# A change to a kernel

A Trainium2 kernel in raw Bass. Each change is traced through the code before it is run; then its result is given, and at the end why.

## The inputs

From the reference program:

~~~python
D_MODEL = 2048
BATCH = 1
SEQ = 256
DEPTH = 1
HEAD_DIM = 128
ATTN_WIDTH = D_MODEL // 2
N_ATTN_HEADS = ATTN_WIDTH // HEAD_DIM
CONV_WIDTH = D_MODEL - ATTN_WIDTH
CONV_GROUPS = CONV_WIDTH // HEAD_DIM
CONV_KERNEL = 31
ROT_DIM = HEAD_DIM // 4
ROPE_THETA = 500000.0
MOBA_BLOCK = 256
MOBA_TOPK = 3
Q_CHUNK = 32
D_FF = 4 * D_MODEL
FFN_CONV_KERNEL = 3
IN_COLS = 3 * ATTN_WIDTH + 2 * CONV_WIDTH
EPS = 1e-5
kernel_name = "hymba_moba_conformer_convffn"
_drawn_inputs = setup_inputs
def setup_inputs(seed: int = 0) -> dict:
    key = jax.random.key(seed)
    ks = jax.random.split(key, 16)
    f32 = jnp.float32
    nrm = lambda k, shape, s: jax.random.normal(k, shape, f32) * s
    return {
        "x": nrm(ks[0], (BATCH, SEQ, D_MODEL), 1.0),
        "norm_mix_g": 1.0 + nrm(ks[1], (DEPTH, D_MODEL), 0.02),
        "w_in": nrm(ks[2], (DEPTH, D_MODEL, IN_COLS), D_MODEL ** -0.5),
        "attn_out_g": 1.0 + nrm(ks[3], (DEPTH, ATTN_WIDTH), 0.02),
        "conv_dw_w": nrm(ks[4], (DEPTH, CONV_KERNEL, CONV_WIDTH), CONV_KERNEL ** -0.5),
        "conv_dw_b": nrm(ks[5], (DEPTH, CONV_WIDTH), 0.02),
        "conv_ln_g": 1.0 + nrm(ks[6], (DEPTH, CONV_WIDTH), 0.02),
        "conv_ln_b": nrm(ks[7], (DEPTH, CONV_WIDTH), 0.02),
        "w_out": nrm(ks[8], (DEPTH, D_MODEL, D_MODEL), D_MODEL ** -0.5),
        "norm_ffn_g": 1.0 + nrm(ks[9], (DEPTH, D_MODEL), 0.02),
        "w_up": nrm(ks[10], (DEPTH, D_MODEL, 2 * D_FF), D_MODEL ** -0.5),
        "ffn_dw_w": nrm(ks[11], (DEPTH, FFN_CONV_KERNEL, 2 * D_FF), FFN_CONV_KERNEL ** -0.5),
        "ffn_dw_b": nrm(ks[12], (DEPTH, 2 * D_FF), 0.02),
        "w_down": nrm(ks[13], (DEPTH, D_FF, D_MODEL), D_FF ** -0.5),
        "norm_final_g": 1.0 + nrm(ks[14], (D_MODEL,), 0.02),
    }
def setup_inputs(seed=0):
    import zlib
    import numpy as np
    out = dict(_drawn_inputs(seed))
    spreads = {}
    factors = {'attn_out_g': 5.025,
     'conv_dw_b': 3.365,
     'conv_ln_g': 6.344,
     'conv_ln_b': 7.953,
     'norm_ffn_g': 4.559,
     'ffn_dw_b': 4.75,
     'norm_final_g': 2.778}
    for name, (base, spread) in spreads.items():
        noise = np.random.default_rng([zlib.crc32(name.encode()), seed]).standard_normal(out[name].shape)
        drawn = base * np.exp(spread * noise) if base else spread * noise
        out[name] = __import__('jax').numpy.asarray(drawn.astype(out[name].dtype))
    for name, factor in factors.items():
        out[name] = (out[name] * factor).astype(out[name].dtype)
    return out
~~~

## The kernel

This version passes the check below. Parts that the changes do not touch are left out, as marked.

~~~python
import concourse.bass as bass
from concourse import mybir
P = 128
D_MODEL = 2048
SEQ = 256
HEAD = 128
HEADS = 8
ROT = 32
D_FF = 8192
CONV_K = 31
EPS = 1e-5
NEG = -3.0e38
KC = D_MODEL // P
TT = SEQ // P
UNIT = 2048
SLAB = 2 * UNIT
RAWS = 4
HIS = 3
AHEAD = 3
CONV_TILES = 8
C_EARLY = 7
S_V = C_EARLY
S_QK = S_V + 4
S_CLAST = S_QK + HEADS
S_OUT = S_CLAST + 1
S_FFN = S_OUT + 8
GROUPS = 8
GC = D_FF // P // GROUPS
G_SLABS = GC + 4
G_UNITS = 2 * G_SLABS
SLABS = S_FFN + GROUPS * G_SLABS
U_FFN = 2 * S_FFN
# ... lines 33 to 38 stand in the diff
def first_tile(slab):
    return 2 * slab if slab < S_V else 2 * (slab - 4)
def build(nc, x_t, params, rope, final_g, slabs, out):
# ... lines 42 to 49 left out
    HI = RAWS * SLAB * 4
    HX = HI + HIS * UNIT * 4
    MX = HX + KC * 512 * 4
    XT = MX + KC * 512 * 4
    X2 = XT + KC * SEQ * 4
    VV = X2 + TT * D_MODEL * 4
# ... lines 56 to 59 left out
    ONE = IDT + P * 4
# ... lines 61 to 64 left out
    raw = at("raw", 0, [P, RAWS, SLAB])
    w_lo = at("w_lo", 0, [P, RAWS, SLAB], f32r)
    w_hi = at("w_hi", HI, [P, HIS, UNIT], f32r)
    hx = at("hx", HX, [P, KC, 512], f32r)
    mixed = at("mixed", MX, [P, KC, 512], f32r)
    xn = at("xn", MX, [P, KC, SEQ])
    MXB = MX + HEADS * 512 * 4
    odd_taps = at("odd_taps", MXB, [P, SEQ])
    nrm = at("nrm", MXB + 1024, [P, 4, SEQ])
    conv = at("conv", MXB + 8192, [P, CONV_TILES, SEQ])
# ... lines 75 to 81 left out
    attn = at("attn", o + 4608, [P, SEQ])
# ... lines 83 to 85 left out
    swish = at("swish", VV, [P, CONV_TILES, SEQ])
# ... lines 87 to 93 left out
    ones = at("ones", ONE, [P, P])
# ... lines 95 to 105 left out
    negmax, L, ms, rL, t1, t2, r, f = (small[:, 2 * i:2 * i + 2] for i in range(8))
    mhalf = small[:, 16:18]
    eps = small[:, 18:19]
    ssq = small[:, 20:28]
# ... lines 110 to 119 stand in the diff
             "fin_in fin_sq fin_pow fin_ready pad_ready x2_final").split()
    S = {n: nc.alloc_semaphore(n) for n in names}
    slab_loaded = [nc.alloc_semaphore(f"slab_loaded{i}") for i in range(RAWS)]
    x_loaded = [nc.alloc_semaphore(f"x_loaded{i}") for i in range(4)]
    out_stored = [nc.alloc_semaphore(f"out_stored{i}") for i in range(4)]
# ... lines 125 to 131 stand in the diff
        return raw[:, (u // 2) % RAWS, (u % 2) * UNIT:(u % 2 + 1) * UNIT]
    with nc.Block() as block:
        @block.sync
        def _(sp):
            nq = KC // 4
            for q in range(4):
# ... lines 138 to 146 stand in the diff
                    src = slabs[bass.ds(i * RAWS + s, 1), :, :].rearrange("a p n -> p (a n)")
                    sp.wait_ge(S["unit_done"], i * (2 * RAWS) + (2 * s + 2 - 2 * RAWS))
                    sp.dma_start(raw[:, s, :], src).then_inc(slab_loaded[s], 16)
            sp.wait_ge(S["x2t_done"], 2)
            sp.dma_start(g_row[:, :], final_g).then_inc(S["g_loaded"], 16)
            for k in range(4):
                sp.wait_ge(S["x2_final"], k + 1)
                tk, half = k // 2, k % 2
# ... lines 155 to 159 left out
        def _(pool):
            c = [0]
            def link(ins):
                c[0] += 1
                ins.then_inc(S["consts_ready"], 1)
                pool.wait_ge(S["consts_ready"], c[0])
# ... lines 166 to 183 left out
            for h in range(HEADS):
                pool.wait_ge(S["ms_ready"], h + 1)
                nc.gpsimd.tensor_tensor(r, t2, mhalf, ALU.pow).then_inc(S["pow_done"], 1)
            pool.wait_ge(S["fin_sq"], 1)
            nc.gpsimd.tensor_tensor(rs2, rs1, mhalf, ALU.pow).then_inc(S["fin_pow"], 1)
        CONSTS = 11
        @block.scalar
# ... lines 191 to 200 stand in the diff
            def copy_half(t, done, banks=U):
                a.wait_ge(S["unit_done"], done)
                nc.scalar.activation(right_half[:, t % 4, :], banks[t % 4][:, SEQ:], ACT.Copy)\
# ... lines 204 to 209 left out
            def split_x(n):
                for q in range(4):
                    a.wait_ge(S["xn_ready"], KC * n + (q + 1) * nq)
                    nc.scalar.activation(hx[:, q * nq:(q + 1) * nq, 0:SEQ], xn[:, q * nq:(q + 1) * nq, :], ACT.Copy)\
                        .then_inc(S["xhi_ready"], 1)
            def root(n):
                a.wait_ge(S["var_ready"], n + 1)
                nc.scalar.activation(nrm[:, 1, :], nrm[:, 0, :], ACT.Sqrt).then_inc(S["root_ready"], 1)
# ... lines 218 to 227 stand in the diff
            def sigmoid(j):
                a.wait_ge(S["glu_in"], j + 1)
                nc.scalar.activation(sig[:, :], conv[:, j, :], ACT.Sigmoid).then_inc(S["sig_ready"], 1)
            def softmax_exp(h):
                a.wait_ge(S["max_ready"], h + 1)
                nc.scalar.activation(probs[:, 0:P], scores[:, 0:P], ACT.Exp, bias=negmax[:, 0:1],
                                     accum_out=L[:, 0:1])
                nc.scalar.activation(probs[:, P:384], scores[:, P:384], ACT.Exp, bias=negmax[:, 1:2],
                                     accum_out=L[:, 1:2]).then_inc(S["exp_done"], 1)
            def copy_pt(h):
                a.wait_ge(S["pt_done"], h + 1)
                nc.scalar.activation(probs_t[:, :], DB[1][:, 0:384], ACT.Copy).then_inc(S["pt_copied"], 1)
            def square_pv(h):
                a.wait_ge(S["pv_done"], h + 1)
                for i in range(TT):
# ... lines 243 to 264 stand in the diff
            for j in range(C_EARLY):
# ... lines 266 to 275 stand in the diff
                        nc.scalar.activation(v_tok[:, tk, (n // 2) * 512:(n // 2 + 1) * 512],
                                             DB[(n // 2) * 2 + tk][:, :], ACT.Copy).then_inc(S["v_ready"], 1)
# ... lines 278 to 302 stand in the diff
                    copy_half(TILES_IN + 4 * n + k, u + 2, U if n % 2 == 0 else DB)
                if 4 <= n < 7:
                    a.wait_ge(S["res_ready"], 4 * (n + 1))
                    squares(n - 4, n)
            a.wait_ge(S["sq_added"], 7)
            for k in range(4):
                a.wait_ge(S["res_ready"], 4 * 7 + k + 1)
                nc.scalar.activation(sq[:, k, :], x_res[:, 3 * nq + k, :], ACT.Square).then_inc(S["squared"], 1)
            root(2)
            for tk in (1, 0):
                a.wait_ge(S["x2t_done"], 2 - tk)
                for i in range(4):
                    nc.scalar.activation(x2[:, tk, i * 512:(i + 1) * 512], (DB if tk == 0 else U)[i][:, :],
                                         ACT.Copy).then_inc(S["x2_copied"], 1)
                if tk == 1:
                    split_x(1)
            def group(g, last):
                for k in range(G_UNITS):
                    ahead = k + AHEAD
# ... lines 322 to 328 stand in the diff
                            a.wait_ge(S["cv_ready"], g * (2 * GC) + (k + 1))
                            nc.scalar.activation(gate[:, :], cv[:, k % 4, :], ACT.Silu).then_inc(S["gate_ready"], 1)
                        else:
                            a.wait_ge(S["act_ready"], g * GC + (k // 2 + 1))
# ... lines 333 to 337 left out
            for n in range(4):
                for tk in range(TT):
                    a.wait_ge(S["down_freed"], 2 * (4 * (GROUPS - 1) + n) + tk + 1)
                    if 2 * n + tk:
                        a.wait_ge(S["fin_in"], 2 * n + tk)
                    nc.scalar.activation(junk[:, :], x2[:, tk, n * 512:(n + 1) * 512], ACT.Square,
                                         scale=float(D_MODEL) ** -0.5,
                                         accum_out=ssq[:, 4 * tk + n:4 * tk + n + 1]).then_inc(S["fin_in"], 1)
        @block.vector
        def _(v):
            chain = [0]
            def link(ins):
                chain[0] += 1
# ... lines 351 to 357 stand in the diff
                v.wait_ge(S["half_copied"], t + 1 if copied is None else copied)
                return nc.vector.tensor_tensor(out_ap, U[t % 4][:, 0:SEQ], right_half[:, t % 4, :], ALU.add)
            def add_squares(n, q):
# ... lines 361 to 363 left out
            def inverse_root(n, total, width):
                link(nc.vector.tensor_scalar(nrm[:, 0, :], total, 1.0 / width, EPS, ALU.mult, ALU.add))
                v.sem_inc(S["var_ready"], 1)
                v.wait_ge(S["root_ready"], n + 1)
                link(nc.vector.reciprocal(nrm[:, 2, :], nrm[:, 1, :]))
                link(nc.vector.scalar_tensor_tensor(nrm[:, 1, :], nrm[:, 2, :], -0.5, nrm[:, 2, :],
                                                    ALU.mult, ALU.mult))
                link(nc.vector.tensor_tensor(nrm[:, 1, :], nrm[:, 1, :], nrm[:, 0, :], ALU.mult))
                link(nc.vector.scalar_tensor_tensor(nrm[:, 3, :], nrm[:, 1, :], 1.5, nrm[:, 2, :],
                                                    ALU.add, ALU.mult))
            def norm_x(n, gain):
# ... lines 375 to 388 stand in the diff
            v.wait_ge(S["consts_ready"], CONSTS)
            v.wait_ge(S["sq_summed"], 1)
# ... lines 391 to 397 stand in the diff
            def conv_ops(n, tiles=CONV_TILES):
                until = max(taps[0], min(taps[0] + n, tiles * OPS))
                for k in range(taps[0], until):
                    i, j = divmod(k, OPS)
                    if k >= 2:
                        v.wait_ge(S["conv_op"], k - 1)
                    if j == CONV_K:
                        v.wait_ge(S["conv_op"], k)
                        ins = nc.vector.tensor_tensor(conv[:, i, :], conv[:, i, :], odd_taps[:, :], ALU.add)
                    else:
                        acc = odd_taps[:, :] if j % 2 else conv[:, i, :]
                        win, w = glu[:, i, j:j + SEQ], col(C_CW + CONV_K * i + j)
                        if j == 0:
                            v.wait_ge(S["glu_ready"], i + 1)
                            v.wait_ge(S["pad_ready"], 1)
                            ins = nc.vector.tensor_scalar(acc, win, w, col(C_CB + i), ALU.mult, ALU.add)
                        elif j == 1:
                            ins = nc.vector.tensor_scalar(acc, win, w, None, ALU.mult)
                        else:
# ... lines 417 to 422 stand in the diff
                ins = add_halves(conv[:, j, :], t)
                ins.then_inc(S["tile_freed"], 1)
                v.wait_ge(S["tile_freed"], t + 1)
# ... lines 426 to 430 left out
            def attn_mean_square(h):
                v.wait_ge(S["pv_sq"], h + 1)
                link(nc.vector.reciprocal(rL, L))
# ... lines 434 to 445 stand in the diff
                nc.vector.tensor_tensor(rope_tmp[:, :, :], DB[3][0:ROT, :].rearrange("p (a t) -> p a t", a=2),
                                        cs[:, 1:2, :].to_broadcast([ROT, 2, SEQ]), ALU.mult)
                link(nc.vector.tensor_tensor(rows, rows, cs[:, 0:1, :].to_broadcast([ROT, 2, SEQ]), ALU.mult))
                nc.vector.tensor_tensor(rows, rows, rope_tmp[:, :, :], ALU.add).then_inc(S["roped"], 1)
            def row_max(h):
                v.wait_ge(S["scores_done"], h + 1)
# ... lines 452 to 455 left out
                nc.vector.tensor_scalar(negmax, t1, -1.0, None, ALU.mult).then_inc(S["max_ready"], 1)
            def attn_lo(h):
                v.wait_ge(S["ahi_ready"], h + 1)
                nc.vector.scalar_tensor_tensor(mixed[:, h, SEQ:], DB[3][:, 0:SEQ], col(C_ATT + h),
                                               mixed[:, h, 0:SEQ].bitcast(f32), ALU.mult, ALU.subtract)\
                    .then_inc(S["alo_ready"], 1)
            for j in range(C_EARLY):
                u, t = 2 * j, first_tile(j)
# ... lines 464 to 540 stand in the diff
                                            ALU.add).then_inc(S["half_added"], 1)
                for k in range(4):
                    v.wait_ge(S["half_added"], 4 * n + k + 1)
                    nc.vector.tensor_tensor(x_res[:, 4 * (n % 4) + k, :], banks[k][:, 0:SEQ], right_half[:, k, :],
                                            ALU.add).then_inc(S["res_ready"], 1)
# ... lines 546 to 552 stand in the diff
            G_LINKS = GC * 6
            chain_ffn = chain[0]
            def group(g, last):
                at_ = [0]
                def glink(ins):
                    at_[0] += 1
                    ins.then_inc(S["dve_chain"], 1)
# ... lines 560 to 566 stand in the diff
                        u4, c = up[:, k % 4, :], cv[:, k % 4, :]
                        add_halves(u4[:, 2:2 + SEQ], k, g * (2 * GC) + (T_FFN + k + 1))\
                            .then_inc(S["tile_freed"], 1)
                        v.wait_ge(S["tile_freed"], g * (2 * GC) + (T_FREED + k + 1))
# ... lines 571 to 573 left out
                        ins = nc.vector.scalar_tensor_tensor(c, u4[:, 0:SEQ], w(0), c, ALU.mult, ALU.add)
                        ins.then_inc(S["cv_ready"], 1)
                        if side == 1:
                            v.wait_ge(S["cv_ready"], g * (2 * GC) + (k + 1))
# ... lines 578 to 589 stand in the diff
                        n = (k - 2 * GC) // 2
                        v.wait_ge(S["unit_done"], g * G_UNITS + (U_FFN + k + 1))
                        for tk in range(TT):
                            blk = x2[:, tk, n * 512:(n + 1) * 512]
# ... lines 594 to 616 left out
            for k in range(4):
                tk, c = k // 2, (k % 2) * 1024
# ... lines 619 to 622 left out
        def _(pe):
            def mm(dst, lhsT, rhs, start, stop):
                return nc.tensor.matmul(dst, lhsT, rhs, start=start, stop=stop)
# ... lines 626 to 636 stand in the diff
                    between()
                pe.wait_ge(S["lo_ready"], ready)
# ... lines 639 to 656 stand in the diff
                    for i, c in enumerate(chunks):
                        xh = src[:, c, tk * P:(tk + 1) * P]
                        last = mm(banks[tk][:, :], xh, lo[:, i, :], False, final and i == len(chunks) - 1)
                last.then_inc(S["unit_done"], 1)
            def sum_squares(n):
                parts = [sq_sum[:, q, :] for q in range(4 if n == 0 else 3)]
                parts += [sq[:, k, :] for k in range(4 if n == 1 else 0)]
                for q, part in enumerate(parts):
                    if q < 3 or n == 0:
# ... lines 666 to 672 stand in the diff
            def rope_mm(h):
                pe.wait_ge(S["tile_freed"], first_tile(S_QK + h) + 2)
                if h >= 2:
                    pe.wait_ge(S["alo_ready"], h - 1)
                mm(DB[3][0:ROT, :], rotm[:, :], qk[0:ROT, h % 2, :, :].rearrange("p a t -> p (a t)"), True, True)\
                    .then_inc(S["rope_done"], 1)
            def scores_mm(h):
                pe.wait_ge(S["roped"], h + 1)
# ... lines 681 to 683 left out
            def probs_transpose(h):
                pe.wait_ge(S["exp_done"], h + 1)
                for b in range(3):
                    last = nc.tensor.transpose(DB[1][:, b * P:(b + 1) * P], probs[:, b * P:(b + 1) * P],
# ... lines 688 to 695 left out
            def attn_transpose(h):
                pe.wait_ge(S["an_ready"], 2 * (h + 1))
                for i in range(TT):
                    last = nc.tensor.transpose(DB[3][:, i * P:(i + 1) * P], attn[:, i * P:(i + 1) * P],
# ... lines 700 to 718 left out
                            pv_mm(h)
            for j in range(C_EARLY):
# ... lines 721 to 729 stand in the diff
            pair(S_CLAST, HEADS - 1)
            for n in range(8):
                for i in range(2):
                    u = 2 * (S_OUT + n) + i
                    hi = hi_unit(u).rearrange("p (k d e) -> p k d e", d=4, e=P)
                    lo = lo_unit(u).rearrange("p (k d e) -> p k d e", d=4, e=P)
                    c0 = (n // 4) * 8 + 4 * i
# ... lines 737 to 749 stand in the diff
                                pe.wait_ge(S["tile_freed"], TILES_IN - 3 + k)
                            elif n == 1:
                                pe.wait_ge(S["alo_ready"], HEADS)
                            else:
                                pe.wait_ge(S["res_ready"], 4 * (n - 2) + k + 1)
# ... lines 755 to 761 stand in the diff
                                      i == 1 and c == 3)
# ... lines 763 to 780 stand in the diff
                                               x_res[:, d, tk * P:(tk + 1) * P], ident[:, :])
# ... lines 782 to 798 stand in the diff
                        if n == 0:
                            pe.wait_ge(S["x2_copied"], 8)
# ... lines 801 to 804 left out
                    for i in range(2):
                        k = 2 * GC + 2 * n + i
                        need = None
                        if n == 0:
# ... lines 809 to 815 stand in the diff
def kernel(x, norm_mix_g, w_in, attn_out_g, conv_dw_w, conv_dw_b, conv_ln_g, conv_ln_b, w_out, norm_ffn_g,
           w_up, ffn_dw_w, ffn_dw_b, w_down, norm_final_g):
# ... lines 818 to 822 left out
    slabs = np.empty((SLABS, P, SLAB), np.float32)
# ... lines 824 to 851 left out
    half = ROT // 2
# ... lines 853 to 863 left out
~~~

## The check

Each version is built for the chip and then run in the instruction-level simulator with its race detector on. The run must end, and the outputs must be finite and agree with the reference within bounds. A version can fail by a data race, a semaphore race, a deadlock, NaN or inf, wrong values, a read of memory that it has not written, or a refusal by the build. The simulator fills memory that was never written with NaN and refuses most reads of bytes that still belong to an earlier tile. The race detector takes semaphore waits and drains, with what follows from them, as order. Queue order serves between TensorE's matmuls and transposes, except in the row-tile case below; on another engine it does not order a compute instruction's write after an earlier compute instruction's read, whatever the distance. It also counts as data races, when nothing orders them, two engines on one PSUM bank and 32-partition quadrant, reads included; two matmuls from different row tiles of one tiling mode into one bank and quadrant; and two Pool instructions in which different Q7 cores both read or both write the same 16 partitions, the cores being counted from each operand's start partition. A wait on an engine's compute instruction covers its earlier compute instructions. Most reads of SBUF or PSUM bytes last written under another tensor's name are refused, padding included.

## Change 1, to the kernel above

~~~diff
--- before.py
+++ after.py
@@ -33,6 +33,10 @@
 OUT_TILES = 2 * KC
 TILES_IN = 2 * CONV_TILES + 2 * HEADS
 T_FFN = TILES_IN + OUT_TILES
+V_UNITS = 8
+H_FFN = U_FFN - V_UNITS
+def split_index(u):
+    return u if u < 2 * S_V else u - V_UNITS
 C_MIX, C_FFN, C_ATT, C_CB, C_LG, C_LB, C_CW = 0, 16, 32, 40, 48, 56, 64
 C_FW = C_CW + CONV_TILES * CONV_K
 C_END = C_FW + 4 * 2 * (D_FF // P)
@@ -110,10 +114,10 @@
     rs1, rs2 = small[:, 28:30], small[:, 30:32]
     bank = [nc.alloc_psum_tensor(f"bank{i}", [P, 512], f32) for i in range(8)]
     U, DB = bank[:4], bank[4:]
-    names = ("x_loaded consts_loaded g_loaded out_stored consts_ready hi_ready hi_used lo_ready unit_done "
+    names = ("first_unit consts_loaded g_loaded out_stored consts_ready hi_ready hi_used lo_ready unit_done "
              "half_copied half_added tile_freed squared sq_added sq_summed var_ready root_ready rstd_ready xn_ready "
              "xhi_ready xlo_ready dve_chain glu_in sig_ready glu_ready conv_op v_ready "
-             "qk_ready roped rope_done scores_done max_ready exp_done pt_done pt_copied pv_done pv_sq ms_ready "
+             "qk_ready roped rope_done scores_done max_ready exp_done pt_done pt_copied pv_done pv_sq ms_ready factor_ready "
              "pow_done an_ready at_done ahi_ready alo_ready mean_done centered csq_done cvar_done y_ready "
              "swish_ready chi_ready clo_ready res_ready x2t_done x2_copied "
              "cv_ready gate_ready act_ready act_hi act_lo down_freed "
@@ -125,7 +129,7 @@
     def col(c, n=1):
         return par[:, c:c + n]
     def hi_unit(u):
-        return w_hi[:, u % HIS, :]
+        return w_hi[:, split_index(u) % HIS, :]
     def lo_unit(u):
         return w_lo[:, (u // 2) % RAWS, (u % 2) * UNIT:(u % 2 + 1) * UNIT]
     def raw_unit(u):
@@ -138,9 +142,11 @@
                 sp.dma_start(x_res[:, q * nq:(q + 1) * nq, :], x_t[:, q * nq:(q + 1) * nq, :])\
                     .then_inc(x_loaded[q], 16)
             sp.dma_start(par[:, :], params).then_inc(S["consts_loaded"], 16)
-            for s in range(RAWS):
+            sp.dma_start(raw[:, 0, :UNIT], slabs[0, :, :UNIT]).then_inc(S["first_unit"], 16)
+            sp.dma_start(raw[:, 0, UNIT:], slabs[0, :, UNIT:]).then_inc(slab_loaded[0], 16)
+            for s in range(1, RAWS):
                 sp.dma_start(raw[:, s, :], slabs[s, :, :]).then_inc(slab_loaded[s], 16)
-                if s == 0:
+                if s == 1:
                     sp.dma_start(cs[:, :, :], rope).then_inc(S["consts_loaded"], 16)
             with sp.Fori(1, SLABS // RAWS) as i:
                 for s in range(RAWS):
@@ -191,10 +197,14 @@
         def _(a):
             nq = KC // 4
             def split_hi(u, slab_count=None, before=None):
+                n = split_index(u)
                 if slab_count is None:
-                    slab_count, before = 16 * ((u // 2) // RAWS + 1), u - HIS + 1
-                a.wait_ge(slab_loaded[(u // 2) % RAWS], slab_count)
-                if u >= HIS:
+                    slab_count, before = 16 * ((u // 2) // RAWS + 1), n - HIS + 1
+                if u == 0:
+                    a.wait_ge(S["first_unit"], 16)
+                else:
+                    a.wait_ge(slab_loaded[(u // 2) % RAWS], slab_count)
+                if n >= HIS:
                     a.wait_ge(S["hi_used"], before)
                     a.wait_ge(S["lo_ready"], before)
                 nc.scalar.activation(hi_unit(u), raw_unit(u), ACT.Copy).then_inc(S["hi_ready"], 1)
@@ -218,10 +228,8 @@
             for q in range(4):
                 a.wait_ge(x_loaded[q], 16)
                 squares(q, q)
-            for u in range(AHEAD):
-                if u == 0:
-                    split_hi(0)
             root(0)
+            split_hi(0)
             split_x(0)
             for u in range(1, AHEAD):
                 split_hi(u)
@@ -243,22 +251,31 @@
                     last = nc.scalar.activation(probs[:, i * P:(i + 1) * P], DB[2][:, i * P:(i + 1) * P], ACT.Square,
                                                 scale=float(HEAD) ** -0.5, accum_out=ms[:, i:i + 1])
                 last.then_inc(S["pv_sq"], 1)
+            def attn_scale(h):
+                a.wait_ge(S["factor_ready"], h + 1)
+                for i in range(TT):
+                    nc.scalar.activation(attn[:, i * P:(i + 1) * P], DB[2][:, i * P:(i + 1) * P], ACT.Copy,
+                                         scale=f[:, i:i + 1]).then_inc(S["an_ready"], 1)
             def attn_hi(h):
                 a.wait_ge(S["at_done"], h + 1)
                 nc.scalar.activation(mixed[:, h, 0:SEQ], DB[3][:, 0:SEQ], ACT.Copy, scale=col(C_ATT + h))\
                     .then_inc(S["ahi_ready"], 1)
             def pair(s, h, j=None):
                 u, t = 2 * s, first_tile(s)
-                split_hi(u + AHEAD)
+                if s >= S_V or u + AHEAD < 2 * S_V:
+                    split_hi(u + AHEAD)
                 copy_half(t, u + 1)
                 if j is not None:
                     sigmoid(j)
                 if h is not None:
+                    if h >= 1:
+                        attn_scale(h - 1)
                     softmax_exp(h)
                     copy_pt(h)
                 if h is not None and h >= 1:
                     attn_hi(h - 1)
-                split_hi(u + 1 + AHEAD)
+                if s >= S_V or u + 1 + AHEAD < 2 * S_V:
+                    split_hi(u + 1 + AHEAD)
                 copy_half(t + 1, u + 2)
                 if h is not None:
                     square_pv(h)
@@ -266,10 +283,10 @@
                 pair(j, None, j - 1 if j >= 1 else None)
             for n in range(4):
                 u = 2 * (S_V + n)
-                split_hi(u + AHEAD)
                 if n == 0:
                     sigmoid(C_EARLY - 1)
-                split_hi(u + 1 + AHEAD)
+                for ahead in {0: (), 1: (), 2: (0,), 3: (1, 2)}[n]:
+                    split_hi(2 * S_QK + ahead)
                 if n % 2 == 1:
                     a.wait_ge(S["unit_done"], u + 2)
                     for tk in range(TT):
@@ -278,25 +295,34 @@
             for h in range(HEADS):
                 pair(S_QK + h, h - 1 if h >= 1 else None)
             pair(S_CLAST, HEADS - 1)
+            def swish_half(i):
+                a.wait_ge(S["y_ready"], i + 1)
+                for c in range(4 * i, 4 * i + 4):
+                    nc.scalar.activation(swish[:, c, :], conv[:, c, :], ACT.Silu, scale=col(C_LG + c),
+                                         bias=col(C_LB + c)).then_inc(S["swish_ready"], 1)
+                a.wait_ge(S["swish_ready"], 4 * (i + 1))
+                if i == 0:
+                    a.wait_ge(S["y_ready"], 2)
+                nc.scalar.activation(mixed[:, HEADS + 4 * i:HEADS + 4 * i + 4, 0:SEQ],
+                                     swish[:, 4 * i:4 * i + 4, :], ACT.Copy).then_inc(S["chi_ready"], 1)
             for n in range(8):
                 u = 2 * (S_OUT + n)
                 split_hi(u + AHEAD)
                 if n == 0:
+                    attn_scale(HEADS - 1)
                     attn_hi(HEADS - 1)
                     sigmoid(CONV_TILES - 1)
+                if n == 3:
+                    swish_half(1)
+                split_hi(u + 1 + AHEAD)
+                if n == 1:
+                    for i in range(2):
+                        a.wait_ge(S["centered"], i + 1)
+                        nc.scalar.activation(swish[:, 4 * i:4 * i + 4, :], conv[:, 4 * i:4 * i + 4, :],
+                                             ACT.Square).then_inc(S["csq_done"], 1)
                 if n == 2:
                     root(1)
-                    a.wait_ge(S["y_ready"], 1)
-                    for i in range(CONV_TILES):
-                        nc.scalar.activation(swish[:, i, :], conv[:, i, :], ACT.Silu, scale=col(C_LG + i),
-                                             bias=col(C_LB + i)).then_inc(S["swish_ready"], 1)
-                    a.wait_ge(S["swish_ready"], CONV_TILES)
-                    nc.scalar.activation(mixed[:, HEADS:, 0:SEQ], swish[:, :, :], ACT.Copy)\
-                        .then_inc(S["chi_ready"], 1)
-                split_hi(u + 1 + AHEAD)
-                if n == 1:
-                    a.wait_ge(S["centered"], 1)
-                    nc.scalar.activation(swish[:, :, :], conv[:, :, :], ACT.Square).then_inc(S["csq_done"], 1)
+                    swish_half(0)
                 for k in range(4):
                     if n >= 1:
                         a.wait_ge(S["res_ready"], 4 * (n - 1) + k + 1)
@@ -322,7 +348,7 @@
                     if not (last and ahead >= G_UNITS):
                         split_hi(U_FFN + ahead,
                                  g * (16 * G_SLABS // RAWS) + 16 * (S_FFN // RAWS + ahead // 2 // RAWS + 1),
-                                 g * G_UNITS + (U_FFN + ahead - HIS + 1))
+                                 g * G_UNITS + (H_FFN + ahead - HIS + 1))
                     if k < 2 * GC:
                         copy_half(k, g * G_UNITS + (U_FFN + k + 1))
                         if k % 2 == 0:
@@ -351,7 +377,7 @@
                 ins.then_inc(S["dve_chain"], 1)
                 v.wait_ge(S["dve_chain"], chain[0])
             def split_lo(u, ready=None):
-                v.wait_ge(S["hi_ready"], u + 1 if ready is None else ready)
+                v.wait_ge(S["hi_ready"], split_index(u) + 1 if ready is None else ready)
                 nc.vector.tensor_tensor(lo_unit(u), raw_unit(u), hi_unit(u).bitcast(f32), ALU.subtract)\
                     .then_inc(S["lo_ready"], 1)
             def add_halves(out_ap, t, copied=None):
@@ -375,14 +401,13 @@
                 for c in range(KC):
                     nc.vector.scalar_tensor_tensor(xn[:, c, :], x_res[:, c, :], col(gain + c), nrm[:, 3, :],
                                                    ALU.mult, ALU.mult).then_inc(S["xn_ready"], 1)
-                    if c % 4 == 3 and c > 4:
-                        lo_x(n, c // 4 - 1)
-                lo_x(n, 3)
-            def lo_x(n, q):
-                v.wait_ge(S["xhi_ready"], 4 * n + q + 1)
-                nc.vector.tensor_tensor(hx[:, 4 * q:4 * q + 4, SEQ:], xn[:, 4 * q:4 * q + 4, :],
-                                        hx[:, 4 * q:4 * q + 4, 0:SEQ].bitcast(f32), ALU.subtract)\
-                    .then_inc(S["xlo_ready"], 1)
+                if n == 0:
+                    split_lo(0)
+                for q in range(4):
+                    v.wait_ge(S["xhi_ready"], 4 * n + q + 1)
+                    nc.vector.tensor_tensor(hx[:, 4 * q:4 * q + 4, SEQ:], xn[:, 4 * q:4 * q + 4, :],
+                                            hx[:, 4 * q:4 * q + 4, 0:SEQ].bitcast(f32), ALU.subtract)\
+                        .then_inc(S["xlo_ready"], 1)
             for q in range(4):
                 add_squares(q, q)
             v.wait_ge(S["consts_loaded"], 32)
@@ -391,7 +416,7 @@
             inverse_root(0, DB[0][:, 0:SEQ], D_MODEL)
             norm_x(0, C_MIX)
             nc.vector.memset(glu[:, :, 0:CONV_K - 1], 0.0).then_inc(S["pad_ready"], 1)
-            for u in range(AHEAD):
+            for u in range(1, AHEAD):
                 split_lo(u)
             taps = [0]
             OPS = CONV_K + 1
@@ -417,6 +442,8 @@
                             ins = nc.vector.scalar_tensor_tensor(acc, win, w, acc, ALU.mult, ALU.add)
                     ins.then_inc(S["conv_op"], 1)
                 taps[0] = until
+            CONV_QK = 7
+            CONV_V = 24
             def glu_value(j, t):
                 add_halves(glu[:, j, CONV_K - 1:], t).then_inc(S["tile_freed"], 1)
             def glu_gate_in(j, t):
@@ -434,12 +461,9 @@
                 link(nc.vector.tensor_tensor(t1, rL, rL, ALU.mult))
                 link(nc.vector.tensor_tensor(t1, t1, ms, ALU.mult))
                 nc.vector.tensor_scalar(t2, t1, EPS, None, ALU.add).then_inc(S["ms_ready"], 1)
-            def attn_scale(h):
+            def attn_factor(h):
                 v.wait_ge(S["pow_done"], h + 1)
-                link(nc.vector.tensor_tensor(f, rL, r, ALU.mult))
-                for i in range(TT):
-                    nc.vector.tensor_scalar(attn[:, i * P:(i + 1) * P], DB[2][:, i * P:(i + 1) * P],
-                                            f[:, i:i + 1], None, ALU.mult).then_inc(S["an_ready"], 1)
+                nc.vector.tensor_tensor(f, rL, r, ALU.mult).then_inc(S["factor_ready"], 1)
             def rope_rows(h):
                 rows = qk[0:ROT, h % 2, :, :]
                 v.wait_ge(S["rope_done"], h + 1)
@@ -464,77 +488,82 @@
                 glu_value(j, t)
                 if j >= 1:
                     glu_gate(j - 1)
-                split_lo(u + AHEAD)
+                if u + AHEAD < 2 * S_V:
+                    split_lo(u + AHEAD)
                 conv_ops(6, j)
                 glu_gate_in(j, t + 1)
-                split_lo(u + 1 + AHEAD)
+                if u + 1 + AHEAD < 2 * S_V:
+                    split_lo(u + 1 + AHEAD)
                 conv_ops(7, j)
             for n in range(4):
                 u = 2 * (S_V + n)
-                split_lo(u + AHEAD)
                 if n == 0:
                     glu_gate(C_EARLY - 1)
-                conv_ops(8, C_EARLY)
-                split_lo(u + 1 + AHEAD)
-                conv_ops(8, C_EARLY)
+                conv_ops(CONV_V, C_EARLY)
+                for ahead in {0: (), 1: (), 2: (0,), 3: (1, 2)}[n]:
+                    split_lo(2 * S_QK + ahead)
             for h in range(HEADS + 1):
                 s = S_QK + h
                 u, t = 2 * s, first_tile(s)
-                conv_ops(2, C_EARLY)
                 if h >= 2:
                     attn_mean_square(h - 2)
                 if h >= 1:
                     rope_rows(h - 1)
+                if h >= 2:
+                    attn_factor(h - 2)
                 if h < HEADS:
                     add_halves(qk[:, h % 2, 0, :], t).then_inc(S["tile_freed"], 1)
                 else:
                     glu_value(CONV_TILES - 1, t)
                 if h >= 1:
                     row_max(h - 1)
-                if h >= 2:
-                    attn_scale(h - 2)
                 split_lo(u + AHEAD)
-                conv_ops(5, C_EARLY)
+                conv_ops(CONV_QK, C_EARLY)
                 if h >= 2:
                     attn_lo(h - 2)
                 split_lo(u + 1 + AHEAD)
-                conv_ops(5, C_EARLY)
                 if h < HEADS:
                     add_halves(qk[:, h % 2, 1, :], t + 1).then_inc(S["tile_freed"], 1)
                 else:
                     glu_gate_in(CONV_TILES - 1, t + 1)
+                    conv_ops(CONV_TILES * OPS, C_EARLY)
+            def by_rows(op, row, done):
+                for i in range(2):
+                    half = conv[:, 4 * i:4 * i + 4, :]
+                    nc.vector.tensor_tensor(half, half, row.to_broadcast([P, 4, SEQ]), op).then_inc(S[done], 1)
+            def swish_lo(i):
+                c = slice(HEADS + 4 * i, HEADS + 4 * i + 4)
+                v.wait_ge(S["chi_ready"], i + 1)
+                nc.vector.tensor_tensor(mixed[:, c, SEQ:], swish[:, 4 * i:4 * i + 4, :],
+                                        mixed[:, c, 0:SEQ].bitcast(f32), ALU.subtract)\
+                    .then_inc(S["clo_ready"], 1)
             for n in range(8):
                 u = 2 * (S_OUT + n)
                 banks = U if n % 2 == 0 else DB
                 if n == 0:
                     attn_mean_square(HEADS - 1)
-                    attn_scale(HEADS - 1)
+                    attn_factor(HEADS - 1)
                 split_lo(u + AHEAD)
                 if n == 0:
                     attn_lo(HEADS - 1)
                     glu_gate(CONV_TILES - 1)
                     conv_ops(12)
+                if n == 3:
+                    swish_lo(0)
+                split_lo(u + 1 + AHEAD)
+                if n == 0:
+                    conv_ops(CONV_TILES * OPS)
                 if n == 1:
                     v.wait_ge(S["mean_done"], 1)
                     link(nc.vector.tensor_scalar(nrm[:, 2, :], U[0][:, 0:SEQ], 1.0 / (CONV_TILES * P), None,
                                                  ALU.mult))
-                    nc.vector.tensor_tensor(conv[:, :, :], conv[:, :, :],
-                                            nrm[:, 2:3, :].to_broadcast([P, CONV_TILES, SEQ]), ALU.subtract)\
-                        .then_inc(S["centered"], 1)
+                    by_rows(ALU.subtract, nrm[:, 2:3, :], "centered")
                 if n == 2:
                     v.wait_ge(S["cvar_done"], 1)
                     inverse_root(1, DB[0][:, 0:SEQ], CONV_TILES * P)
-                    nc.vector.tensor_tensor(conv[:, :, :], conv[:, :, :],
-                                            nrm[:, 3:4, :].to_broadcast([P, CONV_TILES, SEQ]), ALU.mult)\
-                        .then_inc(S["y_ready"], 1)
-                split_lo(u + 1 + AHEAD)
-                if n == 0:
-                    conv_ops(CONV_TILES * OPS)
+                    by_rows(ALU.mult, nrm[:, 3:4, :], "y_ready")
                 if n == 3:
-                    v.wait_ge(S["chi_ready"], 1)
-                    nc.vector.tensor_tensor(mixed[:, HEADS:, SEQ:], swish[:, :, :],
-                                            mixed[:, HEADS:, 0:SEQ].bitcast(f32), ALU.subtract)\
-                        .then_inc(S["clo_ready"], 1)
+                    swish_lo(1)
                 for k in range(4):
                     v.wait_ge(S["half_copied"], TILES_IN + 4 * n + k + 1)
                     nc.vector.tensor_tensor(right_half[:, k, :], right_half[:, k, :], x_res[:, 4 * (n % 4) + k, :],
@@ -546,7 +575,7 @@
                 if 4 <= n < 7:
                     add_squares(n, n - 4)
             v.wait_ge(S["sq_summed"], 2)
-            inverse_root(2, DB[0][:, 0:SEQ], D_MODEL)
+            inverse_root(2, U[3][:, 0:SEQ], D_MODEL)
             norm_x(1, C_FFN)
             nc.vector.memset(up[:, :, 0:2], 0.0).then_inc(S["pad_ready"], 1)
             v.wait_ge(S["pad_ready"], 2)
@@ -560,7 +589,7 @@
                     v.wait_ge(S["dve_chain"], g * G_LINKS + (chain_ffn + at_[0]))
                 def split_ahead(ahead):
                     if not (last and ahead >= G_UNITS):
-                        split_lo(U_FFN + ahead, g * G_UNITS + (U_FFN + ahead + 1))
+                        split_lo(U_FFN + ahead, g * G_UNITS + (H_FFN + ahead + 1))
                 for k in range(G_UNITS):
                     if k < 2 * GC:
                         side, fc = k % 2, k // 2
@@ -578,12 +607,15 @@
                             v.wait_ge(S["gate_ready"], g * GC + (fc + 1))
                             glink(nc.vector.tensor_tensor(act32[:, fc % 2, :], gate[:, :], c, ALU.mult))
                             v.sem_inc(S["act_ready"], 1)
-                        split_ahead(k + AHEAD)
+                        if fc < GC - 1:
+                            split_ahead(k + AHEAD)
                         if side == 1:
                             v.wait_ge(S["act_hi"], g * GC + (fc + 1))
                             nc.vector.tensor_tensor(act[:, fc, SEQ:], act32[:, fc % 2, :],
                                                     act[:, fc, 0:SEQ].bitcast(f32), ALU.subtract)\
                                 .then_inc(S["act_lo"], 1)
+                        if fc == GC - 1:
+                            split_ahead(k + AHEAD)
                         continue
                     split_ahead(k + AHEAD)
                     if k % 2 == 1:
@@ -626,11 +658,26 @@
             def tile_unit(u, b, src, ready=None, first_x=None, between=None):
                 hi = hi_unit(u).rearrange("p (k e) -> p k e", e=P)
                 lo = lo_unit(u).rearrange("p (k e) -> p k e", e=P)
-                ready = u + 1 if ready is None else ready
+                ready = split_index(u) + 1 if ready is None else ready
                 pe.wait_ge(S["hi_ready"], ready)
+                if first_x is not None:
+                    for k in range(KC):
+                        if k % 4 == 0:
+                            pe.wait_ge(S["xhi_ready"], first_x + k // 4 + 1)
+                        mm(U[b][:, 0:SEQ], hi[:, k, :], src[:, k, 0:SEQ], k == 0, False)
+                    pe.wait_ge(S["lo_ready"], ready)
+                    for k in range(KC - 1):
+                        mm(U[b][:, 0:SEQ], lo[:, k, :], src[:, k, 0:SEQ], False, False)
+                    for k in range(KC):
+                        if k % 4 == 0:
+                            pe.wait_ge(S["xlo_ready"], first_x + k // 4 + 1)
+                        last = nc.tensor.matmul(U[b][:, SEQ:], hi[:, k, :], src[:, k, SEQ:], start=False,
+                                                stop=False, skip_group_check=True)
+                    last.then_inc(S["hi_used"], 1)
+                    mm(U[b][:, 0:SEQ], lo[:, KC - 1, :], src[:, KC - 1, 0:SEQ], False,
+                       True).then_inc(S["unit_done"], 1)
+                    return
                 for k in range(KC):
-                    if first_x is not None and k % 4 == 0:
-                        pe.wait_ge(S["xlo_ready"], first_x + k // 4 + 1)
                     last = mm(U[b][:, :], hi[:, k, :], src[:, k, :], k == 0, False)
                 last.then_inc(S["hi_used"], 1)
                 if between is not None:
@@ -639,18 +686,18 @@
                 for k in range(KC):
                     last = mm(U[b][:, 0:SEQ], lo[:, k, :], src[:, k, 0:SEQ], False, k == KC - 1)
                 last.then_inc(S["unit_done"], 1)
-            def token_unit(u, banks, src, chunks, first, final, ready=None, need=None):
+            def token_unit(u, banks, src, chunks, first, final, ready, need=None):
                 hi = hi_unit(u).rearrange("p (k e) -> p k e", e=512)
                 lo = lo_unit(u).rearrange("p (k e) -> p k e", e=512)
-                ready = u + 1 if ready is None else ready
                 pe.wait_ge(S["hi_ready"], ready)
-                for tk in range(TT):
-                    for i, c in enumerate(chunks):
-                        if need is not None and tk == 0:
-                            need(c)
-                        xh, xl = src[:, c, tk * P:(tk + 1) * P], src[:, c, SEQ + tk * P:SEQ + (tk + 1) * P]
-                        mm(banks[tk][:, :], xh, hi[:, i, :], first and i == 0, False)
-                        last = mm(banks[tk][:, :], xl, hi[:, i, :], False, False)
+                order = [(i, tk) for tk in range(TT) for i in range(3)] + [(3, tk) for tk in range(TT)]
+                for n, (i, tk) in enumerate(order):
+                    c = chunks[i]
+                    if need is not None and (tk == 0):
+                        need(c)
+                    xh, xl = src[:, c, tk * P:(tk + 1) * P], src[:, c, SEQ + tk * P:SEQ + (tk + 1) * P]
+                    mm(banks[tk][:, :], xh, hi[:, i, :], first and i == 0, False)
+                    last = mm(banks[tk][:, :], xl, hi[:, i, :], False, False)
                 last.then_inc(S["hi_used"], 1)
                 pe.wait_ge(S["lo_ready"], ready)
                 for tk in range(TT):
@@ -666,7 +713,7 @@
                         pe.wait_ge(S["sq_added"], 4 * n + q + 1)
                     else:
                         pe.wait_ge(S["squared"], 7 + q - 2)
-                    last = mm(DB[0][:, 0:SEQ], ones[:, :], part, q == 0, q == len(parts) - 1)
+                    last = mm((DB[0] if n == 0 else U[3])[:, 0:SEQ], ones[:, :], part, q == 0, q == len(parts) - 1)
                 last.then_inc(S["sq_summed"], 1)
             pe.wait_ge(S["consts_ready"], CONSTS)
             sum_squares(0)
@@ -721,9 +768,14 @@
                 pair(j, None)
             for n in range(4):
                 for i in range(2):
-                    half = (n % 2) * 8 + 4 * i
-                    token_unit(2 * (S_V + n) + i, DB[(n // 2) * 2:(n // 2) * 2 + 2], hx, range(half, half + 4),
-                               n % 2 == 0 and i == 0, n % 2 == 1 and i == 1)
+                    u, first, final = 2 * (S_V + n) + i, n % 2 == 0 and i == 0, n % 2 == 1 and i == 1
+                    w = raw_unit(u).rearrange("p (k e) -> p k e", e=512)
+                    pe.wait_ge(slab_loaded[(S_V + n) % RAWS], 16 * ((S_V + n) // RAWS + 1))
+                    for tk in range(TT):
+                        for k in range(4):
+                            last = mm(DB[(n // 2) * 2 + tk][:, :], xn[:, (n % 2) * 8 + 4 * i + k, tk * P:(tk + 1) * P],
+                                      w[:, k, :], first and k == 0, final and k == 3)
+                    last.then_inc(S["unit_done"], 1)
             pe.wait_ge(S["v_ready"], 4)
             for h in range(HEADS):
                 pair(S_QK + h, h - 1)
@@ -737,13 +789,13 @@
                     if n < 4:
                         pe.wait_ge(S["alo_ready"], 4 * (i + 1))
                     else:
-                        pe.wait_ge(S["clo_ready"], 1)
+                        pe.wait_ge(S["clo_ready"], i + 1)
                     banks = U if n % 2 == 0 else DB
                     if n == 2 and i == 0:
-                        pe.wait_ge(S["centered"], 1)
+                        pe.wait_ge(S["centered"], 2)
                     if n == 3 and i == 0:
                         pe.wait_ge(S["var_ready"], 2)
-                    pe.wait_ge(S["hi_ready"], u + 1)
+                    pe.wait_ge(S["hi_ready"], split_index(u) + 1)
                     for k in range(4):
                         if i == 0:
                             if n == 0:
@@ -755,7 +807,19 @@
                         for c in range(4):
                             last = mm(banks[k][:, :], hi[:, c, k, :], mixed[:, c0 + c, :], i == 0 and c == 0, False)
                     last.then_inc(S["hi_used"], 1)
-                    pe.wait_ge(S["lo_ready"], u + 1)
+                    if n == 1 and i == 1:
+                        pe.wait_ge(S["conv_op"], CONV_TILES * (CONV_K + 1))
+                        pe.wait_ge(S["res_ready"], 1)
+                        for c in range(CONV_TILES):
+                            last = mm(U[0][:, 0:SEQ], ones[:, :], conv[:, c, :], c == 0, c == CONV_TILES - 1)
+                        last.then_inc(S["mean_done"], 1)
+                    if n == 2 and i == 1:
+                        pe.wait_ge(S["res_ready"], 5)
+                        for c in range(CONV_TILES):
+                            pe.wait_ge(S["csq_done"], c // 4 + 1)
+                            last = mm(DB[0][:, 0:SEQ], ones[:, :], swish[:, c, :], c == 0, c == CONV_TILES - 1)
+                        last.then_inc(S["cvar_done"], 1)
+                    pe.wait_ge(S["lo_ready"], split_index(u) + 1)
                     for k in range(4):
                         for c in range(4):
                             last = mm(banks[k][:, 0:SEQ], lo[:, c, k, :], mixed[:, c0 + c, 0:SEQ], False,
@@ -763,18 +827,6 @@
                     last.then_inc(S["unit_done"], 1)
                     if n == 0 and i == 0:
                         attn_transpose(HEADS - 1)
-                    if n == 1 and i == 0:
-                        pe.wait_ge(S["conv_op"], CONV_TILES * (CONV_K + 1))
-                        pe.wait_ge(S["res_ready"], 1)
-                        for c in range(CONV_TILES):
-                            last = mm(U[0][:, 0:SEQ], ones[:, :], conv[:, c, :], c == 0, c == CONV_TILES - 1)
-                        last.then_inc(S["mean_done"], 1)
-                    if n == 2 and i == 0:
-                        pe.wait_ge(S["csq_done"], 1)
-                        pe.wait_ge(S["res_ready"], 5)
-                        for c in range(CONV_TILES):
-                            last = mm(DB[0][:, 0:SEQ], ones[:, :], swish[:, c, :], c == 0, c == CONV_TILES - 1)
-                        last.then_inc(S["cvar_done"], 1)
             def to_tokens(tk, chunks):
                 for d in chunks:
                     last = nc.tensor.transpose((DB if tk == 0 else U)[d // 4][:, (d % 4) * P:(d % 4 + 1) * P],
@@ -782,17 +834,17 @@
                 return last
             pe.wait_ge(S["res_ready"], 28)
             to_tokens(1, range(12))
-            pe.wait_ge(S["res_ready"], 29)
             sum_squares(1)
+            pe.wait_ge(S["res_ready"], 32)
+            pe.wait_ge(S["var_ready"], 3)
             to_tokens(1, range(12, KC)).then_inc(S["x2t_done"], 1)
-            pe.wait_ge(S["var_ready"], 3)
             to_tokens(0, range(KC)).then_inc(S["x2t_done"], 1)
             pe.wait_ge(S["x2_copied"], 4)
             def group(g):
                 for k in range(2 * GC):
                     if not (isinstance(g, int) and g == 0 and k < 4):
                         pe.wait_ge(S["tile_freed"], g * (2 * GC) + (TILES_IN + k - 3))
-                    tile_unit(U_FFN + k, k % 4, hx, g * G_UNITS + (U_FFN + k + 1),
+                    tile_unit(U_FFN + k, k % 4, hx, g * G_UNITS + (H_FFN + k + 1),
                               first_x=4 if isinstance(g, int) and g == 0 and k == 0 else None)
                 for n in range(4):
                     if isinstance(g, int) and g == 0:
@@ -809,7 +861,7 @@
                             need = lambda c: pe.wait_ge(S["act_lo"], g * GC + (c + 1))
                         token_unit(U_FFN + k, [DB[(2 * n + tk) % 4] for tk in range(TT)], act,
                                    range(4 * i, 4 * i + 4), i == 0, i == 1,
-                                   g * G_UNITS + (U_FFN + k + 1), need)
+                                   g * G_UNITS + (H_FFN + k + 1), need)
             group(0)
             with pe.Fori(1, GROUPS) as g:
                 group(g)
~~~

### Trace

1. Hunks in order:
- `split_index`, `H_FFN`, `hi_unit`: w_hi slots and hi/lo counts skip the 8 V units.
- Semaphores `first_unit` and `factor_ready`; slab 0 arrives by two DMAs.
- ACT: `split_hi` counts, start order, `attn_scale` moved from DVE, V splits dropped, `swish_half` in halves, FFN counts.
- DVE: `split_lo`, `norm_x`, conv_ops counts, `attn_factor`, `by_rows`, `swish_lo`, statistics from U[3], later `split_ahead`.
- PE: `first_x` branch, `token_unit` order, V from raw and xn, mean and variance sums in i == 1, sum_squares(1) in U[3].

2. Counts. S_V=7, S_QK=11, S_OUT=20, S_FFN=28, U_FFN=56, H_FFN=48. Early splits are u=0..13. At j=5, u=10, 13 passes and 14 does not; at j=6 neither does. V then splits 22 at n=2 and 23, 24 at n=3, on ACT and DVE alike. The first pair at u=22 continues with 25. Indices 13, 14, 15, 16, 17 have no gap.

3. Are w_hi slots reused safely? Index 14 waits for `hi_used` and `lo_ready` 12; index 16 waits for 14. PE has posted 14 of each `hi_used` by the end of the early loop, and DVE 14 `lo_ready`. Index 17 waits for 15, the first QK unit, whose PE work needs `v_ready` 4; ACT posts that before the pair. In FFN, G_UNITS=24 is a multiple of 3, so slots repeat per group, and the count is g*24+48+ahead-2. Consistent.

4. Slab 0. `split_hi(0)` waits for `first_unit` 16, and `split_hi(1)` for `slab_loaded[0]` 16. The refill waits for `unit_done` 2, behind both. `consts_loaded` still reaches 32.

5. V operands. PE waits on slab 7 for `slab_loaded[3]` 32 and on slab 10 for `slab_loaded[2]` 48. The DMA for slab 11 needs `unit_done` 16, after V's first slab, so no later increment can meet the PE wait. ACT's wait for slab 11 is 48. Each V unit posts `unit_done` once, so SP totals hold. V never makes w_lo, so raw bytes are read under the name raw.

6. Is xn still intact in V? xn is MX..MX+16384; odd_taps, nrm and conv start at MXB=MX+16384. `mixed[:, 0]` is first written by attn_hi(0), after `at_done` 1, behind V on PE. DVE wrote xn before `xlo_ready`, which unit 0 awaited. The operands are fp32 in SBUF, with 512 fp32 columns in one bank. V's first pair uses DB[0:2] and the second DB[2:4], while ACT copies the first.

7. Start order. ACT: root(0), split_hi(0), split_x(0). DVE: inverse_root(0), 16 xn writes, split_lo(0) on `hi_ready` 1, then the low parts. For these ACT needs only `var_ready`, `first_unit` and `xn_ready`; there is no cycle. PE waits for `xhi_ready`, `lo_ready`, then `xlo_ready`.

8. Does `start=False` on U[b][:, SEQ:] add to old data? The Trainium skill's PSUM page says a first matmul clears the bits of the whole 2 KiB bank in its quadrants. The k == 0 left-half matmul does that, so the first right-half one overwrites and the rest add. The product set hi*xh, lo*xh, hi*xl is complete: lo runs 0..14, then 15. The left half closes with stop=True. `skip_group_check=True` covers the right half.

9. Attention scale. `f` is written by attn_factor(h), read by ACT attn_scale(h). Can attn_factor(h+1) overwrite it early? It needs pow_done h+2, from ms_ready, from pv_sq h+2, posted by square_pv(h+1), which follows attn_scale(h) on ACT in the same pair. The wait covers it. rL: attn_mean_square(h+1) needs the same pv_sq, and ACT has awaited factor_ready h+1. L: softmax_exp(h+1) follows attn_scale(h). t1: the unlinked read is behind pow_done before row_max writes. attn: attn_hi(h-1) awaited at_done h before attn_scale(h) writes. attn_transpose awaits an_ready 2(h+1). The lines of pv_mm that guard DB[2] are left out.

10. Can this deadlock? DVE trip h needs pv_sq h-1 from the preceding ACT pair, rope_done h from PE (alo_ready h-2, given last trip), then posts factor_ready and max_ready. ACT consumes them in that order. At the last head, ACT runs attn_scale(7) and attn_hi(7) before split 44; PE's attn_transpose(7) follows unit 40 and needs neither.

11. Conv. Early work is capped at 224 ops, reached at h=7; conv_ops(CONV_TILES * OPS, C_EARLY) at h=8 adds none. Tile 7 follows glu_gate(7). Each op waits for k-1, and odd_taps' reader at k=32i+31 is complete before k=32i+33 writes.

12. Mean, n=1, i=1. split_hi(46) has index 38 and needs hi_used 36, which unit 43 posts before the mean wait. conv_op 256 and res_ready 1 come from DVE's n=0. U[0] is rewritten at n=2 only after centered 2. Variance, n=2, i=1: split_hi(48) needs hi_used 38, from unit 45, again before the wait. DB[0] is free at res_ready 5, and n=3 waits for var_ready 2. No cycle.

13. Overlap of mixed heads 8..11 with nrm: bytes MXB..MXB+8192. swish_half(0) writes after y_ready 2, so both reads of nrm row 3 are over. Heads 12..15 lie on conv; swish_half(1) awaits swish_ready 8, covering Silu reads of all conv tiles. swish_lo(0) and (1) wait for chi_ready 1 and 2. PE waits for clo_ready i+1 for exactly those four heads. The second by_rows starts after cvar_done, hence csq_done 2 and centered 2. swish is overwritten after y_ready, behind PE's variance reads.

14. The tail. At res_ready 28, U is free (n=6) and x_res 0..11 are final. Transposes fill U[0..2], and sum_squares(1) uses U[3]. It waits sq_added 5..7 and squared 8..11; ACT posts 4+3+4=11. DVE reads U[3], then posts var_ready 3; only afterwards does PE put chunks 12..15 there. DB transposes follow res_ready 32. U is reused after x2_copied 4.

15. FFN. Token order is chunks 0,1,2 per tk, then 3 for both; need(c) runs for each chunk at tk=0 before either bank's use of chunk 3, and each bank starts at i=0. At k=15 DVE waits for act_hi before split 18; units 16 and 17 were split at k=13 and 14, and ACT's split_hi(18) needs only unit 15. No loop.

16. No fault is found. The riskiest new access is swish_half's write of mixed over nrm and conv, closed by `a.wait_ge(S["y_ready"], 2)` and the swish_ready wait. The remaining doubt is the left-out DB[2] guard in pv_mm and the split accumulation. The forecast is a pass.

Verdict before the run: it passes the check (chance of passing: 84 in 100).

### Result

The version passed the check.

## Why change 1 passed

A near version failed with a data race:

~~~text
RaceCondition: Single-core race (core 0)
WRITE(w_hi_51) without proper synchronization with prior op READ(w_hi_51) which is PE instruction #52, but this WRITE is only synchronized with PE instructions through #51.
Prior Instruction I-3575 :  PE Matmult out=[dt.float32@bank0_set+256:[[512, 128], [1, 256]]] in=[dt.float32r@hx_52_set+7936:[[8192, 128], [1, 256]], dt.float32r@w_hi_51_set+1920:[[6144, 128], [1, 128]]] start_tensor_calc=False stop_tensor_calc=True tile_size=(128, 128) tile_position=(0, 0)  update:S[unit_done]++1
[cut]
~~~

From that version to this one:

~~~diff
--- before.py
+++ after.py
@@ -667,14 +667,14 @@
                         mm(U[b][:, 0:SEQ], hi[:, k, :], src[:, k, 0:SEQ], k == 0, False)
                     pe.wait_ge(S["lo_ready"], ready)
-                    for k in range(KC):
-                        mm(U[b][:, 0:SEQ], lo[:, k, :], src[:, k, 0:SEQ], False, k == KC - 1)
+                    for k in range(KC - 1):
+                        mm(U[b][:, 0:SEQ], lo[:, k, :], src[:, k, 0:SEQ], False, False)
                     for k in range(KC):
                         if k % 4 == 0:
                             pe.wait_ge(S["xlo_ready"], first_x + k // 4 + 1)
-                        if k == KC - 1:
-                            last.then_inc(S["hi_used"], 1)
                         last = nc.tensor.matmul(U[b][:, SEQ:], hi[:, k, :], src[:, k, SEQ:], start=False,
-                                                stop=k == KC - 1, skip_group_check=True)
-                    last.then_inc(S["unit_done"], 1)
+                                                stop=False, skip_group_check=True)
+                    last.then_inc(S["hi_used"], 1)
+                    mm(U[b][:, 0:SEQ], lo[:, KC - 1, :], src[:, KC - 1, 0:SEQ], False,
+                       True).then_inc(S["unit_done"], 1)
                     return
                 for k in range(KC):
~~~

The easiest place to break is the `first_x` branch of `tile_unit`, where the low-part matmuls come before the last reads of `hi`. ACT refills a w_hi slot after `a.wait_ge(S["hi_used"], before)` and the matching `lo_ready` wait. For index 3, slot 0 again, both counts are 1. So the first `hi_used` must sit on a matmul at or after unit 0's last read of `hi`. Here `last.then_inc(S["hi_used"], 1)` follows the whole loop over `hi[:, k, :], src[:, k, SEQ:]`, so it marks k = 15. A separate `lo` matmul then carries `unit_done`.

The near version put `hi_used` on `last` just before issuing k = 15, so the increment belonged to k = 14. The message's prior read fits exactly: w_hi offset 1920 is 15 × 128, hx offset 7936 is 15 × 512 + 256, and it updates `unit_done`. The write was covered only through PE #51, while the read is #52. The message does not name the writer; it is likely ACT's `split_hi(3)`.

The deciding rule is in the stated check and the message: a wait on an engine's compute instruction covers that instruction and its earlier compute instructions, not the next.

On a chip. No chip run of this version is shown, and a pass in the simulator leaves that open.

The trace in hindsight. The forecast was right. Step 8 came nearest, listing the products of the `first_x` branch, and step 3 relied on the `hi_used` counts. Neither checked which matmul carries the first `hi_used`, the point where the near version failed.

Step 10 is false in "PE's attn_transpose(7) follows unit 40 and needs neither": it waits for `an_ready` 2 × (7 + 1) = 16, which ACT's `attn_scale(7)` posts. There is still no cycle: `attn_scale(7)` waits for `factor_ready` 8, which does not depend on `attn_transpose(7)`, and unit 40, whose attention wait is `alo_ready` 4, needs nothing from `attn_scale(7)`.

The pass settles, for the simulator, the two doubts of step 16: the left-out DB[2] guard in `pv_mm`, and the split accumulation.

To carry over. When matmuls are reordered so that a buffer's last reader moves, check that the increment releasing the buffer sits on that last read, on a later compute instruction of the same engine, or behind a wait or drain that covers that read, not on the one before it.
